# A change to a kernel

A Trainium2 kernel in Tile for eight cores. Each change is traced through the code before it is run; then its result is given, and at the end why.

## The reference

~~~python
import math
import jax, jax.numpy as jnp
from jax import lax
import numpy as np
D_MODEL = 1024
BATCH = 1
SEQ = 2048
DEPTH = 1
CHUNK = 64
Q_BLOCK = 128
HEAD_DIM = 64
D_MIX = D_MODEL
A_HEADS = 8
A_WIDTH = A_HEADS * HEAD_DIM
A_KV_DIM = HEAD_DIM
IDX_HEADS = 4
IDX_DIM = 64
TOPK_MAX = 256
B_HEADS = 8
B_KV_HEADS = 2
B_GROUP = B_HEADS // B_KV_HEADS
B_WIDTH = B_HEADS * HEAD_DIM
WINDOW = 128
WIN_CHUNKS = WINDOW // CHUNK
N_ALIBI = A_HEADS + B_HEADS
ALPHA = (2 * DEPTH) ** 0.25
BETA = (8 * DEPTH) ** -0.25
LN_EPS = 1e-5
SPLITS = (A_WIDTH, A_KV_DIM, A_KV_DIM, A_WIDTH, IDX_HEADS * IDX_DIM, IDX_DIM, IDX_HEADS,
          B_WIDTH, B_KV_HEADS * HEAD_DIM, B_KV_HEADS * HEAD_DIM, B_WIDTH)
IN_COLS = sum(SPLITS)
V_SLICES = (2, 9)
kernel_name = "hybrid_dsa_swa_sink_deepnorm"
def alibi_slopes(n):
    return np.array([2.0 ** (-8.0 * (i + 1) / n) for i in range(n)], dtype=np.float32)
def layer_norm(x, g, b):
    xf = x.astype(jnp.float32)
    mu = jnp.mean(xf, axis=-1, keepdims=True)
    var = jnp.mean(jnp.square(xf - mu), axis=-1, keepdims=True)
    y = (xf - mu) * lax.rsqrt(var + LN_EPS)
    return (y * g.astype(jnp.float32) + b.astype(jnp.float32)).astype(x.dtype)
def sparse_indexed_attention(qa, ka, va, qi, ki, wi, slopes):
    bn, L, _ = qa.shape
    k_top = min(TOPK_MAX, L // 4)
    n_blk = L // Q_BLOCK
    q_b = qa.reshape(bn, n_blk, Q_BLOCK, A_HEADS, HEAD_DIM).transpose(1, 0, 2, 3, 4)
    qi_b = qi.reshape(bn, n_blk, Q_BLOCK, IDX_HEADS, IDX_DIM).transpose(1, 0, 2, 3, 4)
    w_b = wi.reshape(bn, n_blk, Q_BLOCK, IDX_HEADS).transpose(1, 0, 2, 3)
    key_chunk = jnp.arange(L) // CHUNK
    idx_scale = IDX_HEADS ** -0.5 * IDX_DIM ** -0.5
    attn_scale = HEAD_DIM ** -0.5
    slopes = jnp.asarray(slopes)
    def one_block(args):
        blk, q_blk, qi_blk, w_blk = args
        t = blk * Q_BLOCK + jnp.arange(Q_BLOCK)
        t_chunk = t // CHUNK
        dots = jnp.einsum('bqhd,bsd->bqhs', qi_blk, ki).astype(jnp.float32)
        score = jnp.einsum('bqh,bqhs->bqs', w_blk.astype(jnp.float32) * idx_scale,
                           jax.nn.relu(dots))
        visible = key_chunk[None, :] <= t_chunk[:, None]
        score = jnp.where(visible[None], score, -jnp.inf)
        _, idx = lax.top_k(score, k_top)
        k_sel = jax.vmap(lambda kk, ii: kk[ii])(ka, idx)
        v_sel = jax.vmap(lambda vv, ii: vv[ii])(va, idx)
        logits = jnp.einsum('bqhd,bqkd->bqhk', q_blk, k_sel).astype(jnp.float32) * attn_scale
        dist = jnp.abs(t[None, :, None] - idx).astype(jnp.float32)
        logits = logits - slopes[None, None, :, None] * dist[:, :, None, :]
        valid = (idx // CHUNK) <= t_chunk[None, :, None]
        logits = jnp.where(valid[:, :, None, :], logits, -jnp.inf)
        p = jax.nn.softmax(logits, axis=-1).astype(v_sel.dtype)
        return jnp.einsum('bqhk,bqkd->bqhd', p, v_sel)
    out = lax.map(one_block, (jnp.arange(n_blk), q_b, qi_b, w_b))
    return out.transpose(1, 0, 2, 3, 4).reshape(bn, L, A_WIDTH)
def sink_window_attention(qb, kb, vb, sinks, slopes):
    bn, L, _ = qb.shape
    nc = L // CHUNK
    q = qb.reshape(bn, nc, CHUNK, B_KV_HEADS, B_GROUP, HEAD_DIM)
    k = kb.reshape(bn, nc, CHUNK, B_KV_HEADS, HEAD_DIM)
    v = vb.reshape(bn, nc, CHUNK, B_KV_HEADS, HEAD_DIM)
    pad = ((0, 0), (WIN_CHUNKS - 1, 0), (0, 0), (0, 0), (0, 0))
    kp = jnp.pad(k, pad)
    vp = jnp.pad(v, pad)
    k_band = jnp.concatenate([kp[:, j:j + nc] for j in range(WIN_CHUNKS)], axis=2)
    v_band = jnp.concatenate([vp[:, j:j + nc] for j in range(WIN_CHUNKS)], axis=2)
    logits = jnp.einsum('bcqkgd,bcskd->bckgqs', q, k_band).astype(jnp.float32) * HEAD_DIM ** -0.5
    chunk_ids = jnp.arange(nc)[:, None]
    q_pos = chunk_ids * CHUNK + jnp.arange(CHUNK)[None, :]
    k_pos = (chunk_ids - (WIN_CHUNKS - 1)) * CHUNK + jnp.arange(WINDOW)[None, :]
    dist = jnp.abs(q_pos[:, :, None] - k_pos[:, None, :]).astype(jnp.float32)
    sl = jnp.asarray(slopes).reshape(B_KV_HEADS, B_GROUP)
    logits = logits - sl[None, None, :, :, None, None] * dist[None, :, None, None, :, :]
    valid = k_pos >= 0
    logits = jnp.where(valid[None, :, None, None, None, :], logits, -jnp.inf)
    sink = jnp.broadcast_to(sinks.astype(jnp.float32).reshape(1, 1, B_KV_HEADS, B_GROUP, 1, 1),
                            logits.shape[:-1] + (1,))
    p = jax.nn.softmax(jnp.concatenate([logits, sink], axis=-1), axis=-1)[..., :-1]
    out = jnp.einsum('bckgqs,bcskd->bcqkgd', p.astype(v_band.dtype), v_band)
    return out.reshape(bn, L, B_WIDTH)
def hybrid_mixer(x, w_in, w_out, sinks):
    proj = jnp.einsum('bld,dc->blc', x, w_in)
    offsets = [int(o) for o in np.cumsum(SPLITS)[:-1]]
    qa, ka, va, ga, qi, ki, wi, qb, kb, vb, gb = jnp.split(proj, offsets, axis=-1)
    slopes = alibi_slopes(N_ALIBI)
    ya = sparse_indexed_attention(qa, ka, va, qi, ki, wi, slopes[0::2])
    yb = sink_window_attention(qb, kb, vb, sinks, slopes[1::2])
    y = jnp.concatenate([ya * jax.nn.silu(ga), yb * jax.nn.silu(gb)], axis=-1)
    return jnp.einsum('blc,cd->bld', y, w_out)
def setup_float32(seed: int = 0) -> dict:
    key = jax.random.key(0)
    k_x, k_in, k_out, k_sink, k_g, k_b = jax.random.split(key, 6)
    x = jax.random.normal(k_x, (BATCH, SEQ, D_MODEL), jnp.float32)
    col_scale = np.concatenate([np.full((s,), BETA if i in V_SLICES else 1.0, np.float32)
                                for i, s in enumerate(SPLITS)])
    w_in = (jax.random.normal(k_in, (DEPTH, D_MODEL, IN_COLS), jnp.float32)
            * (D_MODEL ** -0.5) * jnp.asarray(col_scale))
    w_out = jax.random.normal(k_out, (DEPTH, D_MIX, D_MODEL), jnp.float32) * (D_MIX ** -0.5) * BETA
    sinks = jax.random.normal(k_sink, (DEPTH, B_HEADS), jnp.float32) * 0.5
    ln_g = 1.0 + 0.02 * jax.random.normal(k_g, (DEPTH, D_MODEL), jnp.float32)
    ln_b = 0.02 * jax.random.normal(k_b, (DEPTH, D_MODEL), jnp.float32)
    return {"x": x, "w_in": w_in, "w_out": w_out, "sinks": sinks, "ln_g": ln_g, "ln_b": ln_b}
def reference_float32(x, w_in, w_out, sinks, ln_g, ln_b):
    for layer in range(DEPTH):
        y = hybrid_mixer(x, w_in[layer], w_out[layer], sinks[layer])
        x = layer_norm(ALPHA * x + y, ln_g[layer], ln_b[layer])
    return x
_drawn_inputs = setup_float32
def setup_float32(seed=0):
    import zlib
    import numpy as np
    out = dict(_drawn_inputs(seed))
    spreads = {}
    factors = {}
    for name, (base, spread) in spreads.items():
        noise = np.random.default_rng([zlib.crc32(name.encode()), seed]).standard_normal(out[name].shape)
        drawn = base * np.exp(spread * noise) if base else spread * noise
        out[name] = __import__('jax').numpy.asarray(drawn.astype(out[name].dtype))
    for name, factor in factors.items():
        out[name] = (out[name] * factor).astype(out[name].dtype)
    return out
def setup_inputs():
    return {k: jnp.asarray(v).astype(jnp.bfloat16) for k, v in setup_float32(0).items()}
def reference(**inputs):
    out = reference_float32(**{k: v.astype(jnp.float32) for k, v in inputs.items()})
    return jax.tree.map(lambda v: v.astype(jnp.bfloat16), out)
~~~

## The kernel

This version passes the check below. Parts that the changes do not touch are left out, as marked.

~~~python
import math
from statistics import NormalDist
import numpy as np
import ml_dtypes
import concourse.bass as bass
import concourse.tile as tile
from concourse import mybir
from concourse.kernels.custom_comms.mesh import tile_mesh_einops_device
from concourse.libnrt import PhysicalAddress, get_dma_mask_from_physical
from concourse.replica_groups import logical_to_physical_core_id
BF = mybir.dt.bfloat16
F32 = mybir.dt.float32
ACTF = mybir.ActivationFunctionType
ALU = mybir.AluOpType
AX = mybir.AxisListType
bf = ml_dtypes.bfloat16
GROUP = [list(range(8))]
NP = 8
PEN = 2.0 ** 60
CLIP = 0.75
DELTA = 4.0
EPSZ = 2.0 ** -100
SLOPES = np.array([2.0 ** (-8.0 * (i + 1) / 16) for i in range(16)], dtype=np.float32)
SLA, SLB = SLOPES[0::2], SLOPES[1::2]
ALPHA = float(2 ** 0.25)
NEG = -1e18
PIECES = [[(0, 512), (512, 1024)], [(0, 256), (256, 512), (512, 768), (768, 1024)]]
HO = [0, 2, 4, 6, 1, 3, 5, 7]
def input_shard_spec():
    return {}
def split3(v):
    h = v.astype(bf)
    m = (v - h.astype(np.float32)).astype(bf)
    l = (v - h.astype(np.float32) - m.astype(np.float32)).astype(bf)
    return h, m, l
def host_consts():
# ... lines 37 to 92 left out
    tie = np.zeros((18, 2048), np.float32)
    tie[0] = -((s + 1) // 128 * 128)
    tie[1] = -((s + 1) % 128)
# ... lines 96 to 110 left out
    sm = np.tile(np.array([1, -1, 0, 1, 2, 3, 4, 5, 6, 7, 8], np.float32)[None], (128, 1))
# ... lines 112 to 115 left out
def kernel(tc, ins, outs):
    nc = tc.nc
    C = {k: nc.inline_tensor(v, name="cst_" + k) for k, v in host_consts().items()}
# ... lines 119 to 122 left out
    SYNC = mybir.DependencyInfo(mybir.DependencyClass.Sync, mybir.DependencyReason.DATA)
# ... lines 124 to 131 left out
    ):
        def psa():
            return PSA.tile([128, 512], F32, name="ps")
        def psl():
            return PSL.tile([128, 2, 512], F32, name="pl")
        def psbf():
            t = PSA.tile([128, 512], F32, name="ps")
            return t[:].bitcast(BF).rearrange("p (k c) -> p k c", k=8)
        wv = w_in.rearrange("(k p) c -> p k c", p=128)
        early = P.tile([128, 7168], BF, name="early")
        xk = early[:, 0:2048].rearrange("p (a d) -> p a d", a=2)
        def loadw(name, c0, n, o=None):
            if o is None:
                tl = P.tile([128, 8, n], BF, name=name)[:]
            else:
                tl = early[:, o:o + 8 * n].rearrange("p (k c) -> p k c", k=8)
            return tl, nc.sync.dma_start(out=tl, in_=wv[:, :, c0:c0 + n])
        ident = P.tile([128, 128], BF, name="ident")
        perm = P.tile([128, 128], BF, name="perm")
# ... lines 151 to 156 left out
        xq = P.tile([128, 2, 1024], BF, name="xq")
# ... lines 158 to 161 left out
        e2 = P.tile([128, 8, 16], BF, name="e2")
        eb = P.tile([128, 64], BF, name="eb")
        qa = P.tile([128, 8, 256], BF, name="qa")
        R1 = P.tile([128, 8, 2, 256], BF, name="R1")
        nc.sync.dma_start(out=R1[64:72, :, 1, :], in_=C["alk"].rearrange("a (r c) -> a r c", r=8))
        nc.sync.dma_start(out=qa[64:72, :, :], in_=C["alq"][bass.ds(pid, 1), :, :].rearrange("o a (h q) -> (o a) h q", h=8))
        big = {0: P.tile([128, 4096], BF, name="big0"), 1: P.tile([128, 4096], BF, name="big1"),
               2: P.tile([128, 8192], BF, name="big2")}
        WOFF = {0: (0, 0), 1476: (1, 0), 640: (2, 0), 2244: (2, 4096)}
        bulk = []
        def loadbig(c0):
            u, o = WOFF[c0]
            v = big[u][:, o:o + 4096].rearrange("p (k c) -> p k c", k=8)
            bulk.append(nc.sync.dma_start(out=v, in_=wv[:, :, c0:c0 + 512]))
            return v
# ... lines 177 to 183 left out
        hide = P.tile([128, 4, 128], BF, name="hide")
        bulk.append(nc.sync.dma_start(out=hide[:], in_=C["hide"].rearrange("p (a q) -> p a q", a=4)))
        tq = P.tile([128, 2], F32, name="tq")
        bulk.append(nc.sync.dma_start(out=tq[:], in_=C["tq"][bass.ds(pid, 1), :, :].rearrange("o p c -> (o p) c")))
        ebl = P.tile([64, 128], F32, name="ebl")
        bulk.append(nc.sync.dma_start(out=ebl[:], in_=C["ebl"][bass.ds(pid, 1), :, :].rearrange("o p c -> (o p) c")))
        wo = P.tile([128, 8, 1024], BF, name="wo")
        bulk.append(nc.sync.dma_start(out=wo[:, 0:4, :], in_=w_out[0:512, :].rearrange("(k p) c -> p k c", p=128)))
        bulk.append(nc.sync.dma_start(out=wo[:, 4:8, :], in_=w_out[512:1024, :].rearrange("(k p) c -> p k c", p=128)))
        lg = P.tile([128, 1024], BF, name="lg")
        lb = P.tile([128, 1024], BF, name="lb")
        bulk.append(nc.sync.dma_start(out=lg[:], in_=ins["ln_g"][0:1, :].broadcast_to([128, 1024])))
        bulk.append(nc.sync.dma_start(out=lb[:], in_=ins["ln_b"][0:1, :].broadcast_to([128, 1024])))
        vis = P.tile([128, 16], F32, name="vis")
        nc.gpsimd.dma_start(out=vis[:], in_=C["vis"][:, :])
        tab = P.tile([128, 8, 2], F32, name="tab")
        nc.gpsimd.dma_start(out=tab[:], in_=C["tab"].rearrange("p (c t) -> p c t", t=2))
        sm = P.tile([128, 11], F32, name="sm")
        nc.gpsimd.dma_start(out=sm[:], in_=C["sm"][:, :])
        tsel = P.tile([128, 128], BF, name="tsel")
        nc.vector.memset(tsel[:], 0.0)
        nc.gpsimd.dma_start(out=tsel[0:18, :], in_=C["tsel"][:, :])
        tie = P.tile([128, 2048], BF, name="tie")
        nc.vector.memset(tie[:], 0.0)
        nc.gpsimd.dma_start(out=tie[0:18, :], in_=C["tie"][:, :])
        sk = P.tile([128, 4], BF, name="sk")
        for u in range(2):
            nc.gpsimd.dma_start(out=sk[64 * u:64 * u + 64, :], in_=ins["sinks"][0:1, u::2].broadcast_to([64, 4]))
        Z = P.tile([128, 2, 5], F32, name="Z")
        nc.gpsimd.memset(Z[:, :, 1:2], 0.0)
        skc = P.tile([128, 4], F32, name="skc")
        skn = P.tile([128, 4], F32, name="skn")
        onef = P.tile([128, 1], F32, name="onef")
# ... lines 217 to 224 left out
        warm = P.tile([128, 1], F32, name="warm")
        nc.gpsimd.memset(warm[:], 0.0)
        nc.scalar.activation(warm[:], warm[:], ACTF.Silu)
        fuel = P.tile([128, 512], BF, name="fuel")
        nc.vector.memset(fuel[:], 0.0)
        def keep_warm(n, ps, after=None):
            for i in range(n):
                m = nc.tensor.matmul(ps, lhsT=fuel[:, 0:128], rhs=fuel[:], start=True, stop=True)
                if i == 0 and after is not None:
                    tc.add_manual_dep(m.ins, after.ins.name, SYNC, reason="keeps the clock up")
        keep_warm(10, psa()[:])
        xkT = early[:, 2048:4096].rearrange("p (k c) -> p k c", k=8)
        xqT = P.tile([128, 8, 256], BF, name="xqT")
        def xpose(src, dst, idn):
            for t in range(2):
                pt = psbf()
                for k in range(8):
                    nc.tensor.transpose(pt[:, k, :], src[:, t, 128 * k:128 * k + 128], idn[:])
                if t == 0:
                    nc.vector.tensor_copy(dst[:, :, 0:128], pt)
                else:
                    nc.vector.tensor_copy(dst[:, 0:4, 128:256], pt[:, 0:4, :])
                    nc.scalar.copy(dst[:, 4:8, 128:256], pt[:, 4:8, :])
        def projT(ps, lhs, rhs):
            for k in range(8):
                nc.tensor.matmul(ps, lhsT=lhs(k), rhs=rhs[:, k, :], start=(k == 0), stop=(k == 7))
        xpose(xk, xkT, ident)
        S1 = P.tile([64, 2, 256], BF, name="S1")
# ... lines 253 to 257 left out
        S2 = P.tile([128, 648], BF, name="S2")
        R2 = P.tile([128, 8, 648], BF, name="R2")
        with tc.collective(replica_groups=GROUP, shared_outs=[R1[0:64]], sems=1) as cg:
# ... lines 261 to 266 left out
            qi = P.tile([128, 4, 256], BF, name="qi")
            nc.gpsimd.memset(qi[64:128], 0.0)
            wi = P.tile([128, 2, 4], F32, name="wi")
            dg = P.tile([128, 2, 4, 128], BF, name="dg")
            for t in (1, 0):
# ... lines 272 to 276 left out
                for h in range(4):
                    eng = nc.vector if t == 1 else nc.gpsimd
                    dgi = eng.tensor_scalar(dg[:, t, h, :], ident[:], wi[:, t, h:h + 1], None, ALU.mult)
                    if t == 1 and h == 0:
                        tc.add_manual_dep(first_bulk.ins, dgi.ins.name, SYNC, reason="behind the first exchange")
            xqTa = P.tile([128, 16, 16, 8], BF, name="xqTa")
# ... lines 283 to 305 left out
        def exchange2():
            with tc.collective(replica_groups=GROUP, shared_outs=[R2[:]], sems=1) as cg:
                n2 = cg.remote_dma_broadcast_einops(R2[:], S2[:], remote_sem=cg.sems[0], repeat="R p f -> S p R f")
                cg.wait_inc(cg.sems[0], n2, acquire=[R2[:]])
        def va_blk(b):
            o = 256 + 196 * (b % 2)
            return R2[:, b // 2, o:o + 65]
        def vb_blk(c0, kv):
            o = 256 + 196 * (c0 % 2) + 65 + 64 * kv
            return R2[:, c0 // 2, o:o + 64]
        NK = [1024, 2048]
        Sc = [P.tile([128, NK[t]], F32, name="Sc%d" % t) for t in range(2)]
        bs = P.tile([128, 2, 2, 6], F32, name="bs")
        def score_dots(t, sc):
            R = W.tile([128, 4, 512], BF, name="R")
# ... lines 321 to 345 left out
        def proj_qa(po):
            for m in range(4):
                projT(po[:, m // 2, 256 * (m % 2):256 * (m % 2) + 256], lambda k: w_qa[:, k, 128 * m:128 * m + 128], xqT)
        def evict_qa(po, u, v, eng):
            eng(qa[0:64, 4 * u + 2 * v:4 * u + 2 * v + 2, :], po[64 * u:64 * u + 64, v].rearrange("p (b q) -> p b q", b=2), 0.125)
        qb = P.tile([128, 32, 2, 4, 8], BF, name="qb")
        nc.gpsimd.memset(qb[0:64, :, 1], 0.0)
        nc.gpsimd.memset(qb[64:128, :, 0], 0.0)
        def wide():
            return PSO.tile([128, 2, 512], F32, name="O")
        def proj_qb():
            po = wide()
            proj_heads(po, w_qb)
            return po
        def proj_heads(po, w):
            for m in range(4):
                projT(po[:, m // 2, 256 * (m % 2):256 * (m % 2) + 256], lambda k: w[:, k, 128 * m:128 * m + 128], xqA)
        def evict_qb(po, kv, u, eng):
            eng(qb[64 * kv:64 * kv + 64, :, kv, u::2, :].rearrange("p c m i -> p m c i"),
                po[64 * u:64 * u + 64, kv, :].rearrange("p (m c i) -> p m c i", m=2, i=8), 0.125)
        gA = P.tile([128, 2, 512], BF, name="gA")
        gB = P.tile([128, 4, 256], BF, name="gB")
        silus = []
        def proj_ga():
            po = wide()
            for t in range(2):
                for k in range(8):
                    nc.tensor.matmul(po[:, t, :], lhsT=xqT[:, k, 128 * t:128 * t + 128], rhs=w_ga[:, k, :],
                                     start=(k == 0), stop=(k == 7))
            return po
        def silu(dst, po):
            silus.append(nc.scalar.activation(dst[:].rearrange("p a b -> p (a b)"), po[:].rearrange("p a b -> p (a b)"), ACTF.Silu))
        def cs(n):
            return n
        Pb = P.tile([128, 32, 64], BF, name="Pb")
        ones = P.tile([128, 64], BF, name="ones")
        nc.gpsimd.memset(ones[:], 1.0)
        vbS = P.tile([128, 16, 128], BF, name="vbS")
        def shift_vb():
            for a in range(2):
                o = 256 + 196 * a + 65
                nc.sync.dma_start(out=vbS[64:128].rearrange("p (r a) d -> p a r d", a=2)[:, a],
                                    in_=R2[0:64, :, o:o + 128])
            nc.gpsimd.memset(vbS[0:64, 0, :], 0.0)
            nc.sync.dma_start(out=vbS[0:64].rearrange("p (r a) d -> p a r d", a=2)[:, 1],
                                in_=R2[64:128, :, 256 + 65:256 + 65 + 128])
            nc.sync.dma_start(out=vbS[0:64].rearrange("p (r a) d -> p a r d", a=2)[:, 0, 1:8],
                                in_=R2[64:128, 0:7, 452 + 65:452 + 65 + 128])
        yB = P.tile([128, 32, 4, 8], BF, name="yB")
        es = P.tile([128, 4, 8], F32, name="es")
        def window_logits(g):
            ps = psa()
            for u in range(8):
# ... lines 399 to 406 left out
                if o0 + 128 <= 256:
                    nc.tensor.matmul(ps[:, 64 * u:64 * u + 64], lhsT=R2[:, r0, o0:o0 + 128], rhs=qb[:, n],
                                     start=True, stop=True)
                else:
                    nc.tensor.matmul(ps[0:64, 64 * u:64 * u + 64], lhsT=R2[:, r0, 192:256], rhs=qb[:, n],
                                     start=True, stop=True)
                    nc.tensor.matmul(ps[64:128, 64 * u:64 * u + 64], lhsT=R2[:, r0 + 1, 0:64], rhs=qb[:, n],
                                     start=True, stop=True)
            return ps
        def window_exp(g, ps):
            pe_ = W.tile([128, 8, 64], BF, name="pe_")
            nc.scalar.activation(pe_[:].rearrange("p a b -> p (a b)"), ps[:], ACTF.Exp)
            return pe_
        def window_mult(g, pe_):
            nc.vector.tensor_tensor(Pb[:, 8 * g:8 * g + 8, :], pe_[:], eb[:].unsqueeze(1).broadcast_to([128, 8, 64]),
                                    ALU.mult)
            if g == 0:
                nc.vector.memset(Pb[0:64, 0, :], 0.0)
                nc.vector.tensor_tensor(Pb[64:128, 0, :], pe0[64:128, :], eb[64:128, :], ALU.mult)
        def window_first():
            ps0 = psl()[:, 0, :]
            nc.tensor.matmul(ps0[64:128, 0:64], lhsT=R2[:, 0, 0:64], rhs=qb[:, 0], start=True, stop=True)
            return ps0
        pe0 = P.tile([128, 64], BF, name="pe0")
        def window_first_exp(ps0):
            nc.scalar.activation(pe0[64:128, :], ps0[64:128, 0:64], ACTF.Exp)
        def window_sums(g, po, pl):
            for u in range(16):
                n = 16 * g + u
                c = cs(n)
                for kv in range(2):
# ... lines 438 to 441 left out
                    for w in range(2):
                        nc.tensor.matmul(po[64 * w:64 * w + 64, 32 * u + 16 * kv:32 * u + 16 * kv + 16], lhsT=vv,
                                         rhs=Pb[:, n, 32 * kv:32 * kv + 32].rearrange("p (m w i) -> p w m i", w=2, i=8)[:, w],
                                         start=True, stop=True, skip_group_check=True)
            for w in range(2):
                nc.tensor.matmul(pl[64 * w:64 * w + 64, :], lhsT=ones[:],
                                 rhs=Pb[:, 16 * g:16 * g + 16, :].rearrange("p n (m w i) -> p w n m i", w=2, i=8)[:, w],
                                 start=True, stop=True, skip_group_check=True)
            ls = W1.tile([128, 16, 4, 8], F32, name="ls")
            rc = W1.tile([128, 512], F32, name="rc")
            return po, pl, ls, rc
        wsum = [P.tile([128, 1], F32, name="wsum%d" % t) for t in range(2)]
        def window_ls(w, t):
            nc.vector.scalar_tensor_tensor(w[2][:].rearrange("p c j i -> p c (j i)"), w[1].rearrange("p (c s) -> p c s", c=16), 0.0,
                                           es[:].rearrange("p j i -> p (j i)").unsqueeze(1).broadcast_to([128, 16, 32]), ALU.add, ALU.add,
                                           accum_out=wsum[t][:])
            nc.gpsimd.tensor_scalar(Z[:, t, 3:4], wsum[t][:], 1e19, None, ALU.is_gt)
        def window_recip(w):
            rc = w[3]
            after_table(nc.scalar.activation(rc[:], w[2][:].rearrange("p c j i -> p (c j i)"), ACTF.Ln))
            nc.scalar.activation(rc[:], rc[:], ACTF.Exp, scale=-1.0)
        def window_out(g, w):
            tmp = W1.tile([128, 512], F32, name="tmp")
            nc.vector.scalar_tensor_tensor(tmp[:], w[0], 1.0 / ALPHA, w[3][:], ALU.mult, ALU.mult)
            nc.gpsimd.tensor_tensor(yB[:, 16 * g:16 * g + 16],
                                    tmp[:].rearrange("p (c j i) -> p c j i", j=4, i=8),
                                    gB[:, :, 128 * g:128 * g + 128].rearrange("p j (c i) -> p c j i", i=8), ALU.mult)
        PB = [P.tile([128, 7168], BF, name="early"), P.tile([128, 4096], BF, name="big0"),
              P.tile([128, 4096], BF, name="big1"), P.tile([128, 8192], BF, name="big2")]
        NQ = [[128 - 16 * max(0, b - 8 * t) for b in range(8 * t + 8)] for t in range(2)]
        off = {}
        for t in range(2):
            o = u = 0
            for b in range(8 * t + 8):
                if t == 1 and b in (0, 4, 8):
                    o, u = 0, u + 1
                off[t, b] = u, o
                o += 8 * NQ[t][b]
        def Pv(t, b):
            u, o = off[t, b]
            return PB[u][:, o:o + 8 * NQ[t][b]].rearrange("p (h q) -> p h q", h=8)
        def attn_logits(t, b, masked):
            nq = NQ[t][b]
            ps2 = psl()
            for g in range(2):
                lv = ps2[:, g, 0:4 * nq].rearrange("p (h q) -> p h q", h=4)
                nc.tensor.matmul(lv, lhsT=R1[0:72, b // 2, 1, 128 * (b % 2):128 * (b % 2) + 128],
                                 rhs=qa[0:72, 4 * g:4 * g + 4, 128 * t:128 * t + nq], start=True, stop=not masked)
                if masked:
                    nc.tensor.matmul(lv, lhsT=sel[t][:, 128 * b:128 * b + 128], rhs=hide[:, :, 0:nq], start=False, stop=True)
            return ps2
        def attn_exp(t, b, ps2):
            nq = NQ[t][b]
            nc.scalar.activation(Pv(t, b).rearrange("p (g h) q -> p g (h q)", g=2), ps2[:, :, 0:4 * nq], ACTF.Exp)
            if b >= 8 * t:
                nc.gpsimd.tensor_tensor(Pv(t, b)[:, :, nq - 16:nq], Pv(t, b)[:, :, nq - 16:nq], e2[:], ALU.mult)
        I32 = mybir.dt.int32
        junkd = P.tile([128, 1024], BF, name="junkd")
        junka = P.tile([128, 2048], BF, name="junka")
        zc = P.tile([128, 4], F32, name="zc")
# ... lines 502 to 504 left out
        V = nc.vector
        TT = V.tensor_tensor
        def st(name, shape, dt=F32):
            return P.tile([128] + shape, dt, name=name)[:]
        X = [st("X%d" % u, [2, 2]) for u in range(2)]
        PZ = st("PZ", [2, 2])
        LH, SB, HL = st("LH", [2, 2]), st("SB", [2, 2]), st("HL", [2, 2])
        E = st("E", [2, 2])
# ... lines 513 to 521 left out
        def count(x_):
            nc.scalar.activation(junka[:], Sc[1][:], ACTF.Sign, bias=x_[:, 0, 1:2], scale=-1.0, accum_out=cS)
            return V.tensor_scalar(junkd[:], Sc[0][:], x_[:, 0, 0:1], None, ALU.is_ge, ALU.add, accum_out=cA)
        def b2(m):
            return m.unsqueeze(1).broadcast_to([128, 2, 2])
        def search_stats():
            mv, sg, lin = st("mv", [2, 2]), st("sg", [2]), st("lin", [3, 2])
# ... lines 529 to 531 left out
            V.tensor_scalar(sg.bitcast(I32), sg.bitcast(I32), 1, None, ALU.logical_shift_right)
            V.tensor_scalar(sg.bitcast(I32), sg.bitcast(I32), 0x1FBD1DF5, None, ALU.add)
            TT(lin, tab[:, 0:3, :], sg.unsqueeze(1).broadcast_to([128, 3, 2]), ALU.mult)
            TT(lin, lin, mv[:, :, 0].unsqueeze(1).broadcast_to([128, 3, 2]), ALU.add)
            x0, g1, g2 = st("x0", [2, 2]), st("g1", [2, 2]), st("g2", [2, 2])
            V.tensor_scalar(g1, lin[:, 1:3, :], 0.05, None, ALU.mult)
            V.tensor_scalar(g2, lin[:, 1:3, :], 0.95, None, ALU.mult)
            TT(x0[:, 0, :], lin[:, 0, :], g1[:, 0, :], ALU.max)
            TT(x0[:, 0, :], x0[:, 0, :], g2[:, 0, :], ALU.min)
            TT(x0[:, 1, :], lin[:, 0, :], g1[:, 1, :], ALU.min)
            TT(x0[:, 1, :], x0[:, 1, :], g2[:, 1, :], ALU.max)
            V.tensor_scalar(X[0][:, 0, :], dz, 0.5, None, ALU.mult)
            V.tensor_copy(PZ[:, 0, :], dz)
# ... lines 545 to 548 left out
        def count_act(dst, src, u, t):
            nc.scalar.activation(junka[:, 0:1024], src, ACTF.Sign, bias=(zc[:, 0:1], tab[:, 7, t:t + 1])[u], scale=-1.0, accum_out=dst)
        def zeros_b():
            count_act(cz[0], Sc[1][:, 0:1024], 0, 1)
            count_act(cz[1], Sc[1][:, 0:1024], 1, 1)
        def zeros_a():
            count_act(cz[4], Sc[0][:], 0, 0)
            count_act(cz[5], Sc[0][:], 1, 0)
        def zeros_last():
            count_act(cz[2], Sc[1][:, 1024:2048], 0, 1)
            V.tensor_scalar(junkd[:], Sc[1][:, 1024:2048], tab[:, 7, 1:2], None, ALU.is_ge, ALU.add, accum_out=cz[3])
        def zeros_early():
            for u, pt in enumerate((X[1], PZ)):
                V.scalar_tensor_tensor(pt[:, 1, 0:1], cz[4 + u], -0.5, tab[:, 6, 0:1], ALU.mult, ALU.add)
                V.scalar_tensor_tensor(pt[:, 1, 1:2], cz[u], -0.5, tab[:, 6, 1:2], ALU.mult, ALU.add)
        def search_init(lin, x0):
            V.scalar_tensor_tensor(PZ[:, 1, 1:2], cz[3], -512.0, PZ[:, 1, 1:2], ALU.add, ALU.add)
            V.scalar_tensor_tensor(X[1][:, 1, 1:2], cz[2], -0.5, X[1][:, 1, 1:2], ALU.mult, ALU.add)
            V.tensor_scalar(nm, PZ[:, 1, :], 0.0, None, ALU.is_le)
            V.tensor_scalar(pm, X[1][:, 1, :], 0.0, None, ALU.is_gt)
            V.copy_predicated(X[0][:, 0, :], nm, x0[:, 1, :])
            V.copy_predicated(X[0][:, 0, :], pm, x0[:, 0, :])
        def search_bracket(lin):
            V.copy_predicated(LH[:, 0, :], pm, X[1][:, 0, :])
            V.copy_predicated(LH[:, 1, :], pm, lin[:, 1, :])
            V.copy_predicated(LH[:, 0, :], nm, lin[:, 2, :])
            V.copy_predicated(LH[:, 1, :], nm, PZ[:, 0, :])
            V.copy_predicated(X[1], b2(nm), PZ)
            V.tensor_scalar(SB, LH, CLIP, None, ALU.mult)
        def remember(x_):
            TT(e_, x_[:, 1, :], x_[:, 1, :], ALU.mult)
            V.tensor_scalar(m3, e_, 16.0, None, ALU.is_le)
            V.copy_predicated(E, b2(m3), x_)
        def search_pass(it, bg):
            G = nc.gpsimd if it > 0 else V
# ... lines 584 to 589 left out
            else:
                if not last:
                    G.tensor_scalar(x75, xp[:, 0, :], CLIP, None, ALU.mult)
                    G.tensor_scalar(m2[:, 0, :], fp, 0.0, None, ALU.is_gt)
                    G.tensor_scalar(m2[:, 1, :], fp, 0.0, None, ALU.is_le)
                G.tensor_tensor(e_, fp, fp, ALU.mult)
                G.tensor_scalar(m3, e_, 16.0, None, ALU.is_le)
            if not last:
                G.tensor_tensor(t_, fp, tab[:, 4, :], ALU.subtract)
                G.tensor_tensor(w_, x_[:, 0, :], xp[:, 0, :], ALU.subtract)
                G.tensor_scalar(sg_, w_, 0.0, 2 * DELTA, ALU.is_gt, ALU.mult)
                G.tensor_tensor(kd, t_, sg_, ALU.add)
                G.tensor_scalar(x25, x_[:, 0, :], 1.0 - CLIP, None, ALU.mult)
                if it > 0:
                    V.copy_predicated(SB, m2, b2(x75))
                G.tensor_tensor(HL, SB, b2(x25), ALU.add)
            bg()
            if it > 0:
                V.copy_predicated(E, b2(m3), xp)
            def diff(t, raw, sc):
                c = slice(t, t + 1)
                if not last:
                    V.scalar_tensor_tensor(d_[t], raw, -sc, kd[:, c], ALU.mult, ALU.add)
                V.scalar_tensor_tensor(f[:, c], raw, sc, tab[:, 3, c], ALU.mult, ALU.add)
            def ratio(t):
                V.reciprocal(d_[t], d_[t])
                TT(p_[t], f[:, t:t + 1], w_[:, t:t + 1], ALU.mult)
            def step(t):
                V.scalar_tensor_tensor(p_[t], p_[t], d_[t], x_[:, 0, t:t + 1], ALU.mult, ALU.add)
            def clip(t):
                V.tensor_scalar(xp[:, 0, t:t + 1], p_[t], HL[:, 0, t:t + 1], HL[:, 1, t:t + 1], ALU.max, ALU.min)
# ... lines 621 to 625 left out
                ratio(0)
                diff(1, cS, -0.5)
                step(0)
                ratio(1)
                step(1)
                clip(1)
                clip(0)
        sel = [P.tile([128, NK[t]], BF, name="sel%d" % t) for t in range(2)]
        NM = 3
        NX = 8
        mT = tie[:, 0:1024].rearrange("p (b q) -> p b q", b=NX)
        Wt = [P.tile([128, NK[t]], F32, name="Wt%d" % t) for t in range(2)]
        cat = P.tile([128, 2, 9], F32, name="cat")
        nE = st("nE", [2])
        c16 = P.tile([128, 16], F32, name="c16")
        def pen(h):
            sl = slice(1024 * h, 1024 * h + 1024)
            nc.scalar.activation(Wt[1][:, sl], Sc[1][:, sl], ACTF.Relu, bias=nE[:, 1:2], scale=PEN)
        jj, sb = st("jj", [2]), st("sb", [2])
        def search_check():
            nc.gpsimd.tensor_scalar(jj, E[:, 1, :], -1.0, 4.25, ALU.mult, ALU.add)
            nc.gpsimd.tensor_scalar(jj, jj, 12582912.0, -12582912.0, ALU.add, ALU.add)
            nc.gpsimd.tensor_tensor(sb, E[:, 1, :], E[:, 1, :], ALU.mult)
            nc.gpsimd.tensor_scalar(sb, sb, 16.0, None, ALU.is_gt)
            nc.gpsimd.tensor_tensor(sb, sb, tab[:, 5, :], ALU.mult)
            nc.gpsimd.tensor_scalar(Z[:, :, 2], sb, 0.0, 1.0, ALU.max, ALU.min)
        def extract_T(t):
            V.tensor_copy(cat[:, t, 0:1], E[:, 0, t:t + 1])
            T, o9 = st("T%d" % t, [1]), st("o9%d" % t, [9])
            V.scalar_tensor_tensor(o9, sm[:, 2:11], jj[:, t:t + 1], cat[:, t, :], ALU.is_equal, ALU.mult, accum_out=T)
            TT(T, T, tab[:, 5, t:t + 1], ALU.min)
            for u in range(t + 1):
                sl = slice(1024 * u, 1024 * u + 1024)
                V.tensor_scalar(sel[t][:, sl], Sc[t][:, sl], T, None, ALU.is_lt)
        def mask_T():
            pv = psl()[:, 0, :].bitcast(BF).rearrange("p (k c) -> p k c", k=8)
            for b in range(NX):
                nc.tensor.transpose(pv[:, b, :], sel[1][:, 128 * b:128 * b + 128], ident[:])
            V.tensor_scalar(mT, pv, -1.0, 1.0, ALU.mult, ALU.add)
        def attn_mult(b):
            TT(Pv(1, b), Pv(1, b), mT[:, b, :].unsqueeze(1).broadcast_to([128, 8, 128]), ALU.mult)
        def attn_pv(t, O, b, start, stop):
            nq = NQ[t][b]
            for p_, h in enumerate(HO):
                nc.tensor.matmul(O[h // 4][0:nq, 65 * (h % 4):65 * (h % 4) + 65], lhsT=Pv(t, b)[:, p_, :],
                                 rhs=va_blk(b), start=(start and h % 4 == 0), stop=stop,
                                 skip_group_check=True)
        every = [[[nc.dram_tensor("every%d%d%d" % (e, t, u), [16, 7, 8, c1 - c0], BF) for u, (c0, c1) in enumerate(PIECES[t * (1 - e)])]
                  for t in range(2)] for e in range(2)]
        SEM = [[0, 2], [7, 9]]
        lc = [P.tile([128, 8], F32, name="lc%d" % t) for t in range(2)]
        lr = [P.tile([128, 8], F32, name="lr%d" % t) for t in range(2)]
        junk8 = P.tile([128, 8], F32, name="junk8")
        def normalise(t, O):
            ygs = []
            rl = W.tile([128, 8], F32, name="rl")
# ... lines 682 to 686 left out
            for g in range(2):
                ya = W1.tile([128, 4, 64], F32, name="ya%d" % g)
                yg = W.tile([128, 256], BF, name="yg%d" % g)
                TT(ya[:], Ovs[g][:, :, 0:64], rl[:, 4 * g:4 * g + 4].unsqueeze(2).broadcast_to([128, 4, 64]), ALU.mult)
                V.scalar_tensor_tensor(yg[:], ya[:].rearrange("p h e -> p (h e)"), 1.0 / ALPHA,
                                       gA[:, t, 256 * g:256 * g + 256], ALU.mult, ALU.mult)
                ygs.append(yg)
            return ygs
        def check_sums(t):
            V.scalar_tensor_tensor(junk8[:], lr[t][:], 0.0, lc[t][:], ALU.add, ALU.not_equal, accum_out=Z[:, t, 0:1])
        bad = P.tile([16, 4], F32, name="bad")
        bads = P.tile([16, 8, 4], F32, name="bads")
        flag = P.tile([16, 1], I32, name="flag")
        ones16 = P.tile([128, 16], F32, name="ones16")
        nc.gpsimd.memset(ones16[:], 1.0)
        nc.gpsimd.memset(bad[:], 0.0)
        def share_flag(ps, cc):
            nc.tensor.matmul(ps, lhsT=ones16[:], rhs=Z[:].rearrange("p t c -> p (t c)"), start=True, stop=True, skip_group_check=True)
            V.reduce_max(bad[:, 0:1], ps, axis=AX.X)
            return cc.remote_dma_broadcast_einops(bads[:], bad[:], remote_sem=cc.sems[6], repeat="R p f -> S p R f")
        def any_flag(n, cc):
            cc.wait_inc(cc.sems[6], n, acquire=[bads[:]])
            V.reduce_max(flag[:], bads[:].rearrange("p r c -> p (r c)"), axis=AX.X)
            return nc.values_load(flag[0:1, 0:1], engines=[ENG.PE, ENG.DVE, ENG.Activation, ENG.Pool])
        def recompute(t, po, Op, S_):
# ... lines 712 to 718 left out
            skb, skf = W1.tile([64, 1], BF, name="skb"), W1.tile([64, 1], F32, name="skf")
            for hh in range(8):
                nc.gpsimd.dma_start(out=skb[8 * hh:8 * hh + 8, :], in_=ins["sinks"][0:1, hh:hh + 1].broadcast_to([8, 1]))
            V.tensor_copy(skf[:], skb[:])
            Lw = Wt[1][0:64, 0:512].rearrange("p (c s) -> p c s", c=4)
            Pw = PB[0][0:64, 0:512].rearrange("p (c s) -> p c s", c=4)
            mw, lw, ew = (W1.tile([64, 4], F32, name=n) for n in ("mw", "lw", "ew"))
            tr_ = S_[:, 1, :].bitcast(BF).rearrange("p (k c) -> p k c", c=64)
            def b4(v):
                return v[:].unsqueeze(2).broadcast_to([64, 4, 128])
            for n0 in range(16 * t, 16 * t + 16, 4):
                for u in range(4):
                    n = n0 + u
                    k0 = 64 * (n - 1)
                    for hf in range(2):
                        kk = max(k0 + 64 * hf, 0)
                        nc.tensor.matmul(S_[0:64, 0, 128 * u + 64 * hf:128 * u + 64 * hf + 64],
                                         lhsT=qb[:, n].rearrange("p a b c -> p (a b c)"),
                                         rhs=R2[:, kk // 256, kk % 256:kk % 256 + 64], start=True, stop=True,
                                         skip_group_check=True)
                TT(Lw, S_[0:64, 0, :].rearrange("p (c s) -> p c s", c=4), ebl[:].unsqueeze(1).broadcast_to([64, 4, 128]), ALU.add)
# ... lines 740 to 759 left out
            D = Wt[0][:] if t == 0 else Sc[1][:]
            L = Wt[1][:, 0:nk]
# ... lines 762 to 765 left out
            PT = PB[0][:, 2048:2048 + nk].rearrange("p (b q) -> p b q", q=128)
            ygs = [W.tile([128, 256], BF, name="yg%d" % g) for g in range(2)]
            mx, l1 = W1.tile([128, 1], F32, name="mx"), W1.tile([128, 1], F32, name="l1")
# ... lines 769 to 792 left out
        def out_first(t, po):
            for n2 in range(2):
                sl = slice(512 * n2, 512 * n2 + 512)
                nc.tensor.matmul(po[n2], lhsT=ident[:], rhs=xq[:, t, sl], start=True, stop=False)
                for k in range(4):
                    nc.tensor.matmul(po[n2], lhsT=yBT[t][:, k, :], rhs=wo[:, 4 + k, sl], start=False, stop=False)
        def out_transpose(ygs, pls):
            pts, yTs = [], []
            for g in range(2):
                pt = pls[g].bitcast(BF).rearrange("p (k c) -> p k c", k=8)
                for k in range(2):
                    nc.tensor.transpose(pt[:, k, :], ygs[g][:, 128 * k:128 * k + 128], perm[:])
                pts.append(pt)
            for g in range(2):
                yT = W1.tile([128, 2, 128], BF, name="yT%d" % g)
                nc.scalar.copy(yT[:], pts[g][:, 0:2, :])
                yTs.append(yT)
            return yTs
        def out_second(po, yTs):
            for g in range(2):
                for n2 in range(2):
                    for k in range(2):
                        nc.tensor.matmul(po[n2], lhsT=yTs[g][:, k, :], rhs=wo[:, 2 * g + k, 512 * n2:512 * n2 + 512],
                                         start=False, stop=(g == 1 and k == 1))
        def layer_norm(t, po, cols=PIECES[1]):
            sd = W.tile([128, 2, 6], F32, name="sd")
            for n2 in range(2):
                V.bn_stats(sd[:, n2, :], po[n2])
            mv = W.tile([128, 2], F32, name="mv")
            V.bn_aggr(mv[:], sd[:])
            rs = W.tile([128, 1], F32, name="rs")
            after_table(nc.scalar.activation(rs[:], mv[:, 1:2], ACTF.Ln, bias=zc[:, 3:4]))
            nc.scalar.activation(rs[:], rs[:], ACTF.Exp, scale=-0.5)
            nm = W.tile([128, 1], F32, name="nm")
            V.scalar_tensor_tensor(nm[:], mv[:, 0:1], -1.0, rs[:], ALU.mult, ALU.mult)
            yn = [W1.tile([128, 512], BF, name="yn%d" % u) for u in range(2)]
            yh = [W.tile([128, 512], BF, name="yo%d" % u) for u in range(2)]
            vn = W1.tile([128, 512], BF, name="vn")
# ... lines 831 to 847 left out
        def ship(t, yo, cc, again=None):
            for arm in tc.SwitchCoreId([mybir.EngineType.Pool] + ([mybir.EngineType.SP] if again is None else []), n=512):
                if again is None:
                    send(t, yo, cc, arm, 0)
                else:
                    with tc.If(again > 0):
                        for v in range(2):
                            send(v, [yo[v][:, c0:c1] for c0, c1 in PIECES[0]], cc, arm, 1)
# ... lines 856 to 875 left out
        yBT = [P.tile([128, 4, 128], BF, name="yBT%d" % t) for t in range(2)]
        def wfin(t):
            nc.gpsimd.tensor_copy(yBT[t][:].rearrange("p j (c i) -> p j c i", i=8),
                                  yB[:, 16 * t:16 * t + 16].rearrange("p c j i -> p j c i"))
        ENG = mybir.EngineType
        NOSYNC = mybir.DependencyInfo(mybir.DependencyClass.NoSync, mybir.DependencyReason.DATA)
        table = []
        def load_table():
            p = nc.scalar.preload_act_table_set("natural_log_exp_and_others")
            for i in silus:
                tc.add_manual_dep(p.ins, i.ins.name, NOSYNC, reason="tables")
            table.append(p)
        def after_table(i):
            tc.add_manual_dep(i.ins, table[0].ins.name, NOSYNC, reason="tables")
        with tc.manual_schedule(engines={ENG.PE, ENG.DVE, ENG.Activation}):
            order = [(1, 0), (1, 1), (0, 0), (0, 1), (1, 2), (1, 3)]
            Rs, L, S, WL = {}, {}, {}, {}
            for n, (t, sc) in enumerate(order):
                Rs[n], f = score_dots(t, sc)
                if n == 0:
                    for d in bulk:
                        tc.add_manual_dep(d.ins, f.ins.name, SYNC, reason="bulk loads behind the first exchange")
# ... lines 898 to 917 left out
            def before(it):
                if it == 2:
                    WL[0] = window_logits(0)
                    WL[1] = window_logits(1)
                    WL["f"] = window_first()
                elif it == 3:
                    S["qa"] = psl()
                    proj_qa(S["qa"])
            mul, mulv = nc.scalar.mul, V.tensor_scalar_mul
            PW = {}
            def acts(it):
# ... lines 929 to 957 left out
                elif it == 7:
# ... lines 959 to 962 left out
                    S["w1"] = window_sums(1, psa()[:], psa()[:])
                    L[0] = attn_logits(1, 0, False)
                    L[1] = attn_logits(1, 1, False)
                    ww = wide()
                    S["po"] = [ww[:, 0, :], ww[:, 1, :]]
                    out_first(0, S["po"])
            def dves(it):
                if it == 5:
                    window_mult(0, PW[0])
                    window_mult(1, PW[1])
                elif it == 6:
                    window_ls(S["w"], 0)
                elif it == 7:
                    window_out(0, S["w"])
                    wfin(0)
                    window_mult(2, PW[2])
                    window_mult(3, PW[3])
# ... lines 980 to 987 left out
            search_check()
            TT(Wt[0][:], Sc[0][:], Wt[0][:], ALU.add)
            for h in (1, 0):
                sl = slice(1024 * h, 1024 * h + 1024)
                nc.gpsimd.tensor_tensor(Wt[1][:, sl], Sc[1][:, sl], Wt[1][:, sl], ALU.subtract)
            V.max(cat[:, 0, 1:9], Wt[0][:])
            for b in range(NM):
                attn_exp(1, b, L[b])
                if b + 2 < NM:
                    L[b + 2] = attn_logits(1, b + 2, False)
            extract_T(0)
            window_ls(S["w1"], 1)
# ... lines 1000 to 1006 left out
            O = [psa()[:], psa()[:]]
            def masked(t, b):
                attn_exp(t, b, attn_logits(t, b, True))
            masked(0, 0)
            masked(0, 1)
            for b in range(2, 8):
                masked(0, b)
                attn_pv(0, O, b - 2, b == 2, False)
            mask_T()
            attn_pv(0, O, 6, False, False)
            attn_pv(0, O, 7, False, True)
            yg = normalise(0, O)
            with tc.collective(replica_groups=GROUP, shared_outs=[e[:, :, :, :] for x_ in every for ee in x_ for e in ee] + [bads[:]], sems=11) as cc:
                for b in range(NM):
                    attn_mult(b)
                L[NM] = attn_logits(1, NM, False)
                attn_exp(1, NM, L[NM])
                attn_mult(NM)
                pt = psl()
                yT = out_transpose(yg, [pt[:, 0, :], pt[:, 1, :]])
                L[NM + 1] = attn_logits(1, NM + 1, False)
                attn_exp(1, NM + 1, L[NM + 1])
                attn_mult(NM + 1)
                out_second(S["po"], yT)
                O = [psa()[:], psa()[:]]
                done = 0
                for b in range(NM + 2, 16):
                    attn_exp(1, b, attn_logits(1, b, b >= NX))
                    if b < NX:
                        attn_mult(b)
                    for c in range(done, b - 2):
                        attn_pv(1, O, c, c == 0, False)
                    done = b - 2
                    if b == 10:
                        yo = layer_norm(0, S["po"], PIECES[0])
                        ship(0, yo, cc)
                po = [psl()[:, 0, :], psl()[:, 0, :]]
                out_first(1, po)
                for c in range(done, 16):
                    attn_pv(1, O, c, False, c == 15)
                tr = wide()
                yg = normalise(1, O)
# ... lines 1049 to 1059 left out
                with tc.If(again > 0):
                    Op, S_ = psa(), wide()
                    for t in range(2):
                        po = [psl()[:, 0, :], psl()[:, 0, :]]
                        recompute(t, po, Op[:], S_)
                        for y, (c0, c1) in zip(layer_norm(t, po), PIECES[1]):
# ... lines 1066 to 1068 left out
~~~

## The check

Each version is built for the chip and then run in the instruction-level simulator with its race detector on. The run must end, and the outputs must be finite and agree with the reference within bounds. A version can fail by a data race, a semaphore race, a deadlock, NaN or inf, wrong values, a read of memory that it has not written, or a refusal by the build. The simulator fills memory that was never written with NaN and refuses most reads of bytes that still belong to an earlier tile. Tile gives a tile its slot at its first write; tiles of one tag take their slots in the order in which the code first writes them, while other ready work may be reordered; a deadlock over slots is found when the kernel is built.

## Change 1, to the kernel above

~~~diff
--- before.py
+++ after.py
@@ -477,6 +477,10 @@
                     o, u = 0, u + 1
                 off[t, b] = u, o
                 o += 8 * NQ[t][b]
+        hk = P.tile([1, 192], BF, name="hk")
+        nc.gpsimd.memset(hk[:], 0.0)
+        nc.gpsimd.memset(hk[:, 64:128], 1.0)
+        nc.gpsimd.memset(hk[:, 128:192].rearrange("p (h q) -> p h q", h=4)[:, :, 8:16], -1e9)
         def Pv(t, b):
             u, o = off[t, b]
             return PB[u][:, o:o + 8 * NQ[t][b]].rearrange("p (h q) -> p h q", h=8)
@@ -486,7 +490,10 @@
             for g in range(2):
                 lv = ps2[:, g, 0:4 * nq].rearrange("p (h q) -> p h q", h=4)
                 nc.tensor.matmul(lv, lhsT=R1[0:72, b // 2, 1, 128 * (b % 2):128 * (b % 2) + 128],
-                                 rhs=qa[0:72, 4 * g:4 * g + 4, 128 * t:128 * t + nq], start=True, stop=not masked)
+                                 rhs=qa[0:72, 4 * g:4 * g + 4, 128 * t:128 * t + nq], start=True, stop=not (masked or b >= 8 * t))
+                if b >= 8 * t and not masked:
+                    nc.tensor.matmul(lv[:, :, nq - 16:nq], lhsT=hk[:, 0:128], rhs=hk[:, 128:192].rearrange("p (h q) -> p h q", h=4),
+                                     start=False, stop=True)
                 if masked:
                     nc.tensor.matmul(lv, lhsT=sel[t][:, 128 * b:128 * b + 128], rhs=hide[:, :, 0:nq], start=False, stop=True)
             return ps2
@@ -632,8 +639,7 @@
                 clip(0)
         sel = [P.tile([128, NK[t]], BF, name="sel%d" % t) for t in range(2)]
         NM = 3
-        NX = 8
-        mT = tie[:, 0:1024].rearrange("p (b q) -> p b q", b=NX)
+        mT = tie[:].rearrange("p (b q) -> p b q", b=16)
         Wt = [P.tile([128, NK[t]], F32, name="Wt%d" % t) for t in range(2)]
         cat = P.tile([128, 2, 9], F32, name="cat")
         nE = st("nE", [2])
@@ -658,12 +664,13 @@
                 sl = slice(1024 * u, 1024 * u + 1024)
                 V.tensor_scalar(sel[t][:, sl], Sc[t][:, sl], T, None, ALU.is_lt)
         def mask_T():
-            pv = psl()[:, 0, :].bitcast(BF).rearrange("p (k c) -> p k c", k=8)
-            for b in range(NX):
+            pv = psl()[:].rearrange("p a b -> p (a b)").bitcast(BF).rearrange("p (k c) -> p k c", k=16)
+            for b in range(16):
                 nc.tensor.transpose(pv[:, b, :], sel[1][:, 128 * b:128 * b + 128], ident[:])
-            V.tensor_scalar(mT, pv, -1.0, 1.0, ALU.mult, ALU.add)
+            for u in range(2):
+                V.tensor_scalar(mT[:, 8 * u:8 * u + 8, :], pv[:, 8 * u:8 * u + 8, :], -1.0, 1.0, ALU.mult, ALU.add)
         def attn_mult(b):
-            TT(Pv(1, b), Pv(1, b), mT[:, b, :].unsqueeze(1).broadcast_to([128, 8, 128]), ALU.mult)
+            TT(Pv(1, b), Pv(1, b), mT[:, b, 0:NQ[1][b]].unsqueeze(1).broadcast_to([128, 8, NQ[1][b]]), ALU.mult)
         def attn_pv(t, O, b, start, stop):
             nq = NQ[t][b]
             for p_, h in enumerate(HO):
@@ -1031,9 +1038,8 @@
                 O = [psa()[:], psa()[:]]
                 done = 0
                 for b in range(NM + 2, 16):
-                    attn_exp(1, b, attn_logits(1, b, b >= NX))
-                    if b < NX:
-                        attn_mult(b)
+                    attn_exp(1, b, attn_logits(1, b, False))
+                    attn_mult(b)
                     for c in range(done, b - 2):
                         attn_pv(1, O, c, c == 0, False)
                     done = b - 2
~~~

### Trace

1. The hunks in order.
 - Hunk 1 adds `hk`, a [1, 192] BF tile in `P`, filled by four-part Pool memsets: 0 overall, 1.0 in 64:128, and -1e9 at q 8:16 of four 16-wide groups in 128:192.
 - Hunk 2 alters `attn_logits`. For an unmasked block with `b >= 8 * t`, the QK matmul does not stop, and a K=1 matmul from `hk` accumulates into the last 16 query columns of each head.
 - Hunk 3 widens `mT` from half of `tie` to all of it, as 16 blocks, and removes `NX`.
 - Hunk 4 makes `mask_T` transpose 16 blocks into both banks of one `psl()` tile, with two DVE evictions. `attn_mult` is cut to `NQ[1][b]` queries.
 - Hunk 5 makes the tail loop use unmasked logits and `attn_mult` for every b from 5 to 15.

2. `hk`: who writes it and when? The three memsets `hk[:]`, `hk[:, 64:128]` and the strided one sit in program order before `attn_logits` is first called, and all touch partition 0. Tile records the overlap between them and the matmul's read. One Q7 core owns partition 0, so the warning about cross-core staleness has no object. The first reader is b=8. After the memsets, 0:64 is 0, 64:128 is 1, and each 16-wide group of 128:192 is eight zeros then eight -1e9. All 192 elements are written. BF holds -1e9 as a finite value. The cost is 384 bytes per partition; the total cannot be formed from the printed lines.

3. Which calls take the new matmul? Blocks of t=0 all come through `masked`, with `masked=True`, so `stop=not (masked or b >= 8 * t)` is False and the `sel` matmul still closes. For t=1, b=0 to 7, `b >= 8` is False and stop is True as before. For t=1, b=8 to 15, the `hk` matmul runs and stops.

4. Shapes of that matmul. At b=8, nq=128: lv is [128, 4, 128], and the output is lv[:, :, 112:128], 4 by 16 columns. At b=12, nq=64: columns 48:64. At b=15, nq=16: columns 0:16, the whole of lv. The rhs is [1, 4, 16] and the lhsT is [1, 128], so K=1, M=128 and N=64. Both operands start at partition 0 and PSUM partitions 0 to 127 are written; bank g holds group g alone. The operands are legal.

5. Does the partial accumulation add or overwrite? The first matmul has `start=True` over all of lv, which by the Trainium skill's PSUM page clears the bank's bits and sets them on its columns. The second, without start, adds where the bit is set, and its columns are a subset. So the sum is right. MATMULs complete in program order, so the first write lands first. A remaining question is the group accounting, since the stop covers only the last 16 columns of each head. `last_mm` changes nothing on the chip, and the pair shares one bank that no other group uses. Whether a check objects is not shown; this stays a small risk.

6. Is -1e9 on the correct eight queries? It hides keys 64 to 127 of block b from columns nq-8 to nq-1. `NQ` shrinks from the high end, so high columns are early queries: for b=8 the last 16 columns belong to the diagonal block, two chunks of eight. If chunks descend, the last eight are the earlier chunk, which must not see the second 64 keys. The lines that build the order (`perm`, `xqTa`, the constants) are left out. `xqTa` has shape [128, 16, 16, 8], a reordering buffer by eights, and `ygs` go through `perm` while `yBT` is chunk-ascending. Both agree with a reversal by chunk of eight, though they do not prove it.

7. Without `hk`, could an invisible key leave anything? `sel` is `Sc < T`, and the old path hid exactly the same entries through `sel` and `hide`. The `mT` product zeroes them now. The danger of a multiplied mask is inf times 0. The largest slope is 2^-0.5, and a key at most 127 ahead adds at most about 90 to a signed-distance logit, less within one chunk (about 45). The -1e9 forces the cross-chunk entries to exp 0, leaving at most 63 positions, near e^45 plus the dot product, finite in BF. `e2` still multiplies before the mask.

8. `mask_T`. `psl()[:]` is [128, 2, 512] F32; flattened it is 1024 F32, bitcast to 2048 BF, and k=16 gives 128 each. Block 0 takes bytes 0 to 255, block 7 ends at 2048, block 8 starts bank 1, and block 15 ends at 4096. No block crosses a bank. Transposes of 2-byte elements with even unit-step runs that start on a 4-byte boundary land in place. `sel[1]` is 2048 wide; `extract_T(1)` loops u = 0, 1 and writes both halves. Its call site is left out, but the passing code's unmasked b < 8 mask and masked b >= 8 logits both needed it. The evictions `pv[:, 8u:8u+8, :]` each stay in one bank, with one PSUM input.

9. `tie` is [128, 2048] BF, so `mT` fits exactly. Its old contents feed the score path, in part unprinted, which precedes `sel[1]` because `Sc` must exist first. Tile orders the overwrite behind those reads. A hidden late reader of the upper half, or a hidden use of `NX`, cannot be excluded, and no printed line has either.

10. Is the mask orientation the same? Old: the sum over q' of sel[q', key] times hide[q', h, q], partitions being keys. New: mT[key, b, q] = 1 - sel[q, 128b + key]. With `hide` diagonal per head these pick the same pair. Slice `0:NQ[1][b]` matches `hide[:, :, 0:nq]`. At b=15 the operands are [128, 8, 16] on both sides; at b=8, [128, 8, 128].

11. Order in the loop. For b=8: PE logits, ACT exp into `Pv`, Pool `e2` on the last 16, DVE `attn_mult`, then `attn_pv` three blocks behind. Each is a tracked write-then-read of the same `Pv`. The last blocks are read after the loop, `for c in range(done, 16)`, by which time their multiplies are issued. Previously DVE did nothing for b >= 8, so a cycle needs checking. At b=10, `attn_mult(10)` precedes `layer_norm(0)` on DVE and `e2` for 10 precedes `ship` in program order. `attn_mult(11)` waits for Pool, which may be behind `ship`; `ship` waits for `layer_norm(0)`, already ahead on DVE. There is no cycle. `psl` tiles are freed by ACT as before, so slot use per iteration is unchanged.

12. Weighing. No race, unwritten read or slot cycle was found, and the masked sums equal those of the old path. The riskiest new access is the K=1 accumulation into `lv[:, :, nq-16:nq]`; the preceding `start=True` matmul over all of lv closes its arithmetic. What remains open is the query order behind `8:16` (wrong values or inf if reversed) and the group accounting's view of a partial stop. The forecast is that the version will pass.

Verdict before the run: it passes the check (chance of passing: 79 in 100).

### Result

The version passed the check.

## Why change 1 passed

A near version produced NaN or inf:

~~~text
concourse.bass_interp.WorkerFailure: Worker process crashed during simulation: 1 (exit code 1)
Worker 1 raised bass_rust.NonfiniteError: dt.float32@pl_1481_set:[[1024, 128], [1, 1024]]_acted has 5 nonfinite elements, 0.003814697265625%
~~~

From that version to this one:

~~~diff
--- before.py
+++ after.py
@@ -478,4 +478,8 @@
                 off[t, b] = u, o
                 o += 8 * NQ[t][b]
+        hk = P.tile([1, 192], BF, name="hk")
+        nc.gpsimd.memset(hk[:], 0.0)
+        nc.gpsimd.memset(hk[:, 64:128], 1.0)
+        nc.gpsimd.memset(hk[:, 128:192].rearrange("p (h q) -> p h q", h=4)[:, :, 8:16], -1e9)
         def Pv(t, b):
             u, o = off[t, b]
@@ -487,5 +491,8 @@
                 lv = ps2[:, g, 0:4 * nq].rearrange("p (h q) -> p h q", h=4)
                 nc.tensor.matmul(lv, lhsT=R1[0:72, b // 2, 1, 128 * (b % 2):128 * (b % 2) + 128],
-                                 rhs=qa[0:72, 4 * g:4 * g + 4, 128 * t:128 * t + nq], start=True, stop=not masked)
+                                 rhs=qa[0:72, 4 * g:4 * g + 4, 128 * t:128 * t + nq], start=True, stop=not (masked or b >= 8 * t))
+                if b >= 8 * t and not masked:
+                    nc.tensor.matmul(lv[:, :, nq - 16:nq], lhsT=hk[:, 0:128], rhs=hk[:, 128:192].rearrange("p (h q) -> p h q", h=4),
+                                     start=False, stop=True)
                 if masked:
                     nc.tensor.matmul(lv, lhsT=sel[t][:, 128 * b:128 * b + 128], rhs=hide[:, :, 0:nq], start=False, stop=True)
~~~

The change drops the `sel`/`hide` matmul for `b >= 8`, so unmasked logits now reach `ACTF.Exp` in `attn_exp`, and `attn_mult` zeroes only afterwards. That is where it could most easily break.

In block 8 the last 16 columns are that block's own queries. The earlier chunk's eight can face keys up to 127 positions ahead. With the largest slope, 2^-0.5, a signed distance term gives about 89.8 before the dot product; fp32 exp overflows near 88.7. The table lines for the distance term are left out, but the message fits.

The `hk` matmul adds -1e9 to columns `8:16` of those 16 for keys 64 to 127, so their exp is 0. Within one chunk the lead is at most 63, about 44.5, which stays finite. It accumulates because `start=True` had just set the bits on all of `lv`, as the PSUM page states.

The near version lacks exactly these lines. Its message counts 5 nonfinite elements in an `_acted` view of `pl_1481`, 128 by 1024: 5 of 131072 is 0.0038147 percent. Two groups of `4 * nq` make 1024 only at nq=128, and of the blocks that lost the `sel`/`hide` matmul only b=8 has that, so likely b=8. The failure is at the Exp, before any mask product. In the kernel before the change `hide` protected these entries.

On a chip. No chip run of this version is shown, and a pass in the simulator leaves that open.

The trace in hindsight. Step 7 decided it: it found the overflow of about 90 and named the -1e9 that removes it.

Step 1 is false in "four-part Pool memsets": there are three memsets, as step 2 says. Step 11 is false in "Previously DVE did nothing for b >= 8": `layer_norm(0, ...)` already ran `V.bn_stats` at `b == 10`. Its order argument still stands, since `attn_mult(10)` comes before that call.

Step 6 inferred the chunk order behind `8:16` from left-out constants; the pass settles it. It also settles step 5's doubt about the group accounting and the partial stop, and step 9's about an unseen `NX` or, on the path that ran, a late reader of `tie`. Step 8's call of `extract_T(1)` rested on left-out lines.

To carry over. When a mask moves from an additive term before Exp to a product after it, bound the logits of the hidden pairs, the positional term included, against fp32 exp overflow near 88.7, and find the line that still suppresses those beyond it.
